# A change to a kernel

A Trainium2 kernel in raw Bass. Each change is traced through the code before it is run; then its result is given, and at the end why.

## The inputs

From the reference program:

~~~python
D_MODEL = 1024
BATCH = 1
SEQ = 512
DEPTH = 2
CHUNK = 64
D_PLE = 256
N_GROUPS = 4
GROUP_W = D_MODEL // N_GROUPS
HEAD_DIM = 64
N_HEADS_GROUP = GROUP_W // HEAD_DIM
D_FF = 2816
NORM_EPS = 1e-6
CONV_W = 4
LRU_C = 8.0
FOX_BLOCK = 128
RW_DECAY_RANK = 64
RW_A_RANK = 64
RW_GATE_RANK = 128
RW_IN_W = 3 * GROUP_W + RW_DECAY_RANK + RW_A_RANK + RW_GATE_RANK
RW_OFFSETS = (GROUP_W, 2 * GROUP_W, 3 * GROUP_W, 3 * GROUP_W + RW_DECAY_RANK,
              3 * GROUP_W + RW_DECAY_RANK + RW_A_RANK)
RW_GN_EPS = 64e-5
SW_WINDOW = 128
SW_WINDOW_CHUNKS = SW_WINDOW // CHUNK
SW_KV_HEADS = 2
KV_W = SW_KV_HEADS * HEAD_DIM
IN_WIDTHS = (GROUP_W, GROUP_W,
             GROUP_W, GROUP_W, GROUP_W, N_HEADS_GROUP,
             GROUP_W, GROUP_W, GROUP_W,
             RW_DECAY_RANK, RW_A_RANK, RW_GATE_RANK,
             GROUP_W, KV_W, KV_W)
D_IN = sum(IN_WIDTHS)
IN_OFFSETS = tuple(int(o) for o in np.cumsum(IN_WIDTHS)[:-1])
~~~

The reference program's inputs, by name, type and shape:

~~~text
x: float32 [1, 512, 1024]
p: float32 [2, 1, 512, 256]
ffn1_pre: float32 [2, 1024]
ffn1_post: float32 [2, 1024]
ffn1_wg: float32 [2, 1024, 2816]
ffn1_wu: float32 [2, 1024, 2816]
ffn1_wd: float32 [2, 2816, 1024]
mix_pre: float32 [2, 1024]
mix_post: float32 [2, 1024]
w_in: float32 [2, 1024, 2820]
lru_conv_w: float32 [2, 4, 256]
lru_conv_b: float32 [2, 256]
lru_wa: float32 [2, 4, 64, 64]
lru_ba: float32 [2, 256]
lru_wx: float32 [2, 4, 64, 64]
lru_bx: float32 [2, 256]
lru_lambda: float32 [2, 256]
fox_fb: float32 [2, 4]
rw_mu: float32 [2, 1024]
rw_w0: float32 [2, 256]
rw_w2: float32 [2, 64, 256]
rw_a0: float32 [2, 256]
rw_a2: float32 [2, 64, 256]
rw_g2: float32 [2, 128, 256]
rw_kk: float32 [2, 256]
rw_ka: float32 [2, 256]
rw_rk: float32 [2, 4, 64]
rw_ln_g: float32 [2, 256]
rw_ln_b: float32 [2, 256]
sw_sinks: float32 [2, 4]
grp_gain: float32 [2, 1024]
w_out: float32 [2, 1024, 1024]
ffn2_pre: float32 [2, 1024]
ffn2_post: float32 [2, 1024]
ffn2_wg: float32 [2, 1024, 2816]
ffn2_wu: float32 [2, 1024, 2816]
ffn2_wd: float32 [2, 2816, 1024]
pe_pre: float32 [2, 1024]
pe_wg: float32 [2, 1024, 1024]
pe_wp: float32 [2, 256, 1024]
pe_post: float32 [2, 1024]
~~~

## The kernel

This version passes the check below. Parts that the changes do not touch are left out, as marked.

~~~python
from contextlib import ExitStack
import numpy as np
import concourse.bass as bass
from concourse import mybir
F32 = mybir.dt.float32
F32R = mybir.dt.float32r
ALU = mybir.AluOpType
ACT = mybir.ActivationFunctionType
AX = mybir.AxisListType
P = 128
SEQ = 512
TB = SEQ // P
D = 1024
KD = D // P
DFF = 2816
KF = DFF // P
DEPTH = 2
GW = 256
NH = 4
HD = 64
DPLE = 256
UNIT = 2048
UP_STEPS = KF // 2
DOWN = KF // 2
FFN_UNITS = 2 * UP_STEPS + DOWN
# ... lines 26 to 37 left out
CH = 64
NCH = SEQ // CH
# ... lines 40 to 53 left out
CST = {}
_at = 0
for _n, _w in (("ident", 128), ("ones", 128), ("bones", 128), ("causal", 128), ("band", 256), ("tri", 128),
# ... lines 57 to 59 left out
NCST = _at
NCST_F32 = CST["mask4"]
# ... lines 62 to 67 left out
LAYER_SEMS = ["small_in", "raw0", "raw1", "hi_done", "lo_done", "unit_done", "sq_ready", "stat_mm", "ysq_rdy", "ysq_sum", "stat_post", "norm_sd",
        "norm_r", "norm_rstd", "rstd_used", "h_f", "h_hi_rdy", "h_rdy", "x_upd", "x_pool", "y_scaled", "sq_pair", "silu_done",
        "act_f", "act_hi_rdy", "act_rdy", "down_d", "y_evac", "dve_step", "act_step", "tile_evac",
        "wf_rdy", "f_mm", "f_t", "f_tr", "f_y", "f_ln", "f_lf", "c_mm", "c_rdy", "cb_mm", "cb_rdy",
        "lam_e", "lam_sp", "lru_xc", "lru_mm", "lru_gt", "lru_a", "lru_t", "lru_s", "lru_poly", "lru_th",
        "lru_y", "at_s", "at_sc", "at_max", "at_es", "at_exp", "at_p", "at_tr", "at_pt", "at_pv",
        "at_y", "z_mixed", "rw_tanh", "rw_lora", "rw_gates", "rw_cum", "rw_E", "rw_kkr", "rw_sqk", "rw_ss",
        "rw_nrm", "rw_ops", "rw_bonus", "rw_tr", "rw_tok", "rw_bon", "rw_A", "rw_am", "rw_xl", "rw_P",
        "rw_Pe", "rw_TP", "rw_updw", "rw_updt", "rw_av", "rw_avE", "rw_m1", "rw_m1E", "rw_vp", "rw_vpE", "rw_u",
        "rw_usb", "rw_x", "rw_s", "rw_y", "rw_yE", "rw_mean", "rw_ym", "rw_ysq", "rw_var", "rw_sd", "rw_kn", "rw_knb", "rw_gs", "rw_gsb",
        "rw_done", "p_in", "p_hi", "p_rdy", "pt_mm", "gate_rdy", "grp_sq", "grp_sum", "grp_mm", "grp_sd", "grp_r",
        "grp_rstd"]
ATT_UNITS = 2 * NH * TB
ATT_TICKS = 3 + ATT_UNITS + 4
R_PREP = 4
DENSE = ["R"] * 7
# ... lines 84 to 90 stand in the diff
class Buffers:
    pass
class Semaphores:
    pass
def make_semaphores(make):
    s = Semaphores()
    s.in_cst, s.in_masks, s.out_dma = make("in_cst"), make("in_masks"), make("out_dma")
    s.in_x = [make(f"in_x{n}") for n in range(KD // 2)]
    s.of_layer = [make(name) for name in LAYER_SEMS]
    (s.small_in, s.raw0, s.raw1, s.hi_done, s.lo_done, s.unit_done, s.sq_ready,
     s.stat_mm, s.ysq_rdy, s.ysq_sum, s.stat_post, s.norm_sd, s.norm_r, s.norm_rstd, s.rstd_used, s.h_f,
     s.h_hi_rdy, s.h_rdy, s.x_upd, s.x_pool, s.y_scaled, s.sq_pair, s.silu_done, s.act_f, s.act_hi_rdy, s.act_rdy,
     s.down_d, s.y_evac, s.dve_step, s.act_step, s.tile_evac, s.wf_rdy, s.f_mm, s.f_t, s.f_tr,
     s.f_y, s.f_ln, s.f_lf, s.c_mm, s.c_rdy, s.cb_mm,
     s.cb_rdy, s.lam_e, s.lam_sp, s.lru_xc, s.lru_mm, s.lru_gt, s.lru_a,
     s.lru_t, s.lru_s, s.lru_poly, s.lru_th, s.lru_y, s.at_s,
# ... lines 107 to 111 left out
     s.rw_vpE, s.rw_u, s.rw_usb, s.rw_x, s.rw_s, s.rw_y, s.rw_yE, s.rw_mean,
# ... lines 113 to 115 left out
     s.grp_rstd) = s.of_layer
    return s
def host_constants():
    c = np.zeros((P, NCST), np.float32)
    i = np.arange(P)
    c[:, CST["ident"]:CST["ident"] + P] = np.eye(P)
    c[:, CST["ones"]:CST["ones"] + P] = 1
    same = (i[:, None] // CH) == (i[None, :] // CH)
# ... lines 124 to 134 left out
    first = (i[:, None] // CH) * CH + CH
    c[:, CST["band"]:CST["band"] + 2 * P] = np.where((w[None] >= first) & (w[None] < first + P), 0, NEG)
    c[:, CST["tri"]:CST["tri"] + P] = i[:, None] <= i[None, :]
    c[:, CST["reset"]:CST["reset"] + SEQ] = (np.arange(SEQ) % CH != 0)[None]
    c[:, CST["cols"]:CST["cols"] + 4] = np.array([EPS, GN_EPS, 1.0, 0.0], np.float32)[None]
    return c
def build(nc, x_in, p_in, units, small, consts, out):
    ctx = ExitStack()
    with ctx:
        def sb(name, shape, dt=F32):
            return ctx.enter_context(nc.sbuf_tensor(name, shape, dt))
        x = sb("x", [P, KD, SEQ])
        raw = sb("raw", [P, 2, UNIT])
        whi = sb("whi", [P, 2, UNIT], F32R)
        wlo = sb("wlo", [P, 2, UNIT], F32R)
        scr = sb("scr", [P, 4, SEQ])
        sm = sb("sm", [P, NSMALL])
        cst = sb("cst", [P, NCST_F32])
        masks = sb("masks", [P, NCST - NCST_F32], mybir.dt.bfloat16)
        sd = sb("sd", [P, 4 * TB])
        rinv = sb("rinv", [P, 4 * TB])
        wf_hi = sb("wf_hi", [P, KD * NH], F32R)
        wf_lo = sb("wf_lo", [P, KD * NH], F32R)
        tiny = sb("tiny", [P, 176])
        base = nc.sbuf_base
        sb("arena", [P, 60 * SEQ])
        def at(name, tile_offset, shape, dt=F32):
            return nc.alloc_sbuf_tensor_at(name, [P] + shape, dt, offset=base + 4 * tile_offset)
        HALF, TOP = 16 * SEQ, 38 * SEQ + 16
        h_hi, h_lo = at("h_hi", 0, [KD, SEQ], F32R), at("h_lo", 8 * SEQ, [KD, SEQ], F32R)
        y_ffn = at("y_ffn", 0, [KD, SEQ])
        act_hi = at("act_hi_t", HALF, [KF, SEQ], F32R)
        act_lo = at("act_lo_t", HALF + KF * SEQ, [KF, SEQ], F32R)
        y_mix, gate = at("y_mix", HALF, [KD, SEQ]), at("gate", HALF + 8 * SEQ, [KD, SEQ])
        ysq = [at("ysq_ffn", HALF, [KD, SEQ]), at("ysq", HALF + 16 * SEQ, [KD, SEQ])]
        p_raw = at("p_raw", 8 * SEQ, [2, SEQ])
        p_hi, p_lo = at("p_hi", 10 * SEQ, [2, SEQ], F32R), at("p_lo", 12 * SEQ, [2, SEQ], F32R)
        o = HALF
        z = at("z", o, [8, SEQ + 1]); o += 8 * (SEQ + 1)
        lg = at("lg", o, [2, SEQ]); o += 1024
        fq = at("fq", o, [2, SEQ]); o += 1024
        fk = at("fk", o, [2, SEQ]); o += 1024
        fv = at("fv", o, [TB, GW]); o += 1024
        sq = at("sq", o, [2, SEQ]); o += 1024
        sk = at("sk", o, [SEQ]); o += 512
        sv = at("sv", o, [TB, 2 * HD]); o += 512
        lx = at("lx", o, [2, SEQ + 3]); o += 2 * (SEQ + 3)
        assert o <= TOP
        def rt(name, tile, shape=None):
            return at(name, TOP + tile * SEQ, shape or [SEQ])
        kr = rt("kr", 0, [2, SEQ])
        e1, e3, e2, bg, kg, nrm, bon, gg = (rt(n, 2 + i) for i, n in enumerate(
            ("e1", "e3", "e2", "bg", "kg", "nrm", "bon", "gg")))
        tok = rt("tok", 10, [4, TB, P])
        st = rt("st", 0, [NCH, HD])
        m1, av, us, yr, vp = rt("m1", 3), rt("av", 4, [8, HD]), rt("us", 5, [8, HD]), rt("yr", 6), rt("vp", 7, [8, HD])
        gsd, ym = rt("gsd", 4), rt("ym", 7)
        am = at("am", 0, [8, 4, P])
        tm, wm, xl, pm = (at(n, 4096 + 1024 * i, [8, P]) for i, n in enumerate(("tm", "wm", "xl", "pm")))
        xc, gr, gi, la, lth = (rt(n, 14 + i) for i, n in enumerate(("xc", "gr", "gi", "la", "lth")))
        cb, prob, probT = rt("cb", 14, [2, SEQ]), rt("prob", 16, [3, SEQ]), rt("probT", 19, [2, SEQ])
        gsq = rt("gsq", 14, [6, SEQ])
        psum = ctx.enter_context(nc.psum_tensor("psum", [P, 8, SEQ], F32))
        s = make_semaphores(lambda name: ctx.enter_context(nc.semaphore(name)))
        b = Buffers()
        b.s, b.x, b.raw, b.whi, b.wlo, b.scr = s, x, raw, whi, wlo, scr
        b.psum, b.sm, b.cst, b.masks, b.sd = psum, sm, cst, masks, sd
        b.rinv, b.wf_hi, b.wf_lo, b.tiny, b.h_hi, b.h_lo = rinv, wf_hi, wf_lo, tiny, h_hi, h_lo
        b.y_ffn, b.act_hi, b.act_lo, b.y_mix, b.gate, b.p_raw = y_ffn, act_hi, act_lo, y_mix, gate, p_raw
        b.p_hi, b.p_lo, b.z, b.lx, b.lg, b.fq = p_hi, p_lo, z, lx, lg, fq
        b.fk, b.fv, b.sq, b.sk, b.sv, b.kr = fk, fv, sq, sk, sv, kr
        b.e1, b.e3, b.e2, b.bg, b.kg, b.nrm = e1, e3, e2, bg, kg, nrm
        b.bon, b.gg, b.tok, b.st, b.m1, b.av = bon, gg, tok, st, m1, av
        b.us, b.yr, b.vp, b.gsd, b.ym, b.am = us, yr, vp, gsd, ym, am
# ... lines 209 to 218 stand in the diff
    s, scr = b.s, b.scr
# ... lines 220 to 230 stand in the diff
            nc.vector.tensor_copy(b.masks[:, :], scr[:, :, :].rearrange("p a n -> p (a n)")[:, 0:NCST - NCST_F32])
def store_output(nc, out, b):
    s = b.s
    with nc.Block() as block:
        @block.sync
        def _(sp):
            for n in range(KD // 2):
                sp.dma_start(out[:, 2 * n:2 * n + 2, :], b.x[:, 2 * n:2 * n + 2, :]).then_inc(s.out_dma, 16)
            sp.wait_ge(s.out_dma, 16 * (KD // 2))
def run_layer(nc, layer, p_in, units, small, b):
    s, x, raw, whi, wlo, scr, psum = b.s, b.x, b.raw, b.whi, b.wlo, b.scr, b.psum
    h_hi, h_lo, y_ffn, y_mix, gate, act_hi, act_lo = b.h_hi, b.h_lo, b.y_ffn, b.y_mix, b.gate, b.act_hi, b.act_lo
    z, lx, lg, fq, fk, fv, sq, sk, sv = b.z, b.lx, b.lg, b.fq, b.fk, b.fv, b.sq, b.sk, b.sv
    sm, cst, sd, rinv, tiny = b.sm, b.cst, b.sd, b.rinv, b.tiny
    V, A, T = nc.vector, nc.scalar, nc.tensor
    def vec(name, j=0, w=1):
        return sm[:, VEC[name] + j:VEC[name] + j + w]
    def mat(name, a, w):
        return sm[:, SM[name] + a:SM[name] + a + w]
    def con(name, a=0, w=P):
        if CST[name] >= NCST_F32:
            return b.masks[:, CST[name] - NCST_F32 + a:CST[name] - NCST_F32 + a + w]
        return cst[:, CST[name] + a:CST[name] + a + w]
    ident, ones, bones = con("ident"), con("ones"), con("bones")
    eps, gn_eps, one = con("cols", 0, 1), con("cols", 1, 1), con("cols", 2, 1)
    YG = [lambda j: lx[:, j, 3:3 + SEQ], lambda j: fq[:, j, :], lambda j: z[:, 4 + j, 1:1 + SEQ], lambda j: fk[:, j, :]]
    SPLIT_ORDER = [0, 1, 2, 3, 6, 7, 4, 5]
    key_sum = [b.cb[:, 0, :], b.cb[:, 1, :], scr[:, 2, :], scr[:, 3, :]]
    la8n, la8p = tiny[:, 0:2], tiny[:, 2:4]
    lam_t = [tiny[:, 4 + 2 * i:6 + 2 * i] for i in range(6)]
    f_y, f_e, f_l, ctok = (tiny[:, 16 + 16 * i:32 + 16 * i] for i in range(4))
    nsink, nmax, esink = tiny[:, 80:84], tiny[:, 84:88], tiny[:, 88:92]
    kam1 = tiny[:, 92:94]
    rsum = tiny[:, 96:128]
    rinv_a = tiny[:, 128:160]
    knorm, gnorm = tiny[:, 160:168], tiny[:, 168:176]
    def ubase(stage):
        return {0: U_FFN1, 1: U_FFN2}[stage]
    def sp_program(sp):
        sp.dma_start(sm[:, :], small[bass.ds(layer, 1)].rearrange("a p n -> (a p) n")).then_inc(s.small_in, 16)
        lu = units[bass.ds(layer, 1)].rearrange("a u p n -> (a u) p n")
        for j in range(2):
            sp.dma_start(raw[:, j, :], lu[j]).then_inc(s.raw0 if j == 0 else s.raw1, 16)
        with sp.Fori(0, NUNITS // 2 - 1) as i:
            for j in range(2):
                src = units[bass.ds(layer, 1), bass.ds(2 * i + (2 + j), 1)].rearrange("a u p n -> (a u p) n")
                sp.wait_ge(s.lo_done, 2 * i + (j + 1))
                sp.dma_start(raw[:, j, :], src).then_inc(s.raw0 if j == 0 else s.raw1, 16)
    def pool_program(pool):
        def lo(j, u):
# ... lines 281 to 291 left out
        def help_norm(n, y):
            q = PRE[n]
            def add_pair(i):
                pool.wait_ge(s.sq_ready, KD * q + 2 * i + 2)
                a = 2 * (i % 2)
                nc.gpsimd.tensor_tensor(scr[:, a, :], scr[:, a, :], scr[:, a + 1, :], ALU.add).then_inc(s.sq_pair, 1)
# ... lines 298 to 312 left out
    def spread(bank, column):
        for t in range(TB):
            last = T.matmul(psum[:, bank, t * P:(t + 1) * P], column(t), ident, start=True, stop=True)
        return last
    def spread_heads(bank, values):
        for hh in range(2):
            for t in range(TB):
                last = T.matmul(psum[hh * HD:(hh + 1) * HD, bank, t * P:(t + 1) * P],
                                values[:, 2 * t + hh:2 * t + hh + 1].broadcast_to([P, HD]), ident, start=True, stop=True)
        return last
    def head_sums(bank, src):
        for t in range(TB):
            last = T.matmul(psum[:, bank, 2 * t:2 * t + 2], src[:, t * P:(t + 1) * P], bones[:, 0:P:HD],
                            start=True, stop=True)
        return last
    def pe_attention(pe):
        pe.wait_ge(s.f_t, 1)
        for t in range(TB):
            last = T.transpose(psum[:, 2, t * NH:(t + 1) * NH], b.probT[0:NH, 0, t * P:(t + 1) * P], ident[0:NH, 0:NH])
# ... lines 332 to 341 stand in the diff
        for h in range(NH):
            spread(h, lambda t: ctok[:, t * NH + h:t * NH + h + 1].broadcast_to([P, P])).then_inc(s.cb_mm, 1)
        yield
        def scores(n):
            kind, h, i = n // 16, (n // 4) % 4, n % 4
            if n >= 2:
                pe.wait_ge(s.at_sc, n - 1)
            else:
                pe.wait_ge(s.cb_rdy, n + 1)
            q = slice(i * P, (i + 1) * P)
            if kind == 0:
                r = slice(HD * (h % 2), HD * (h % 2) + HD)
                w = (i + 1) * P
                T.matmul(psum[:, n % 2, 0:w], fq[r, h // 2, q], fk[r, h // 2, 0:w], start=True, stop=False)
                last = T.matmul(psum[:, n % 2, w - P:w], ident, con("causal"), start=False, stop=True)
            else:
                r = slice(HD * (h // 2), HD * (h // 2) + HD)
# ... lines 359 to 362 left out
        def key_blocks(n):
            kind, i = n // 16, n % 4
            return list(range(0, i + 1)) if kind == 0 else list(range(max(i - 1, 0), i + 1))
# ... lines 366 to 374 left out
        def weigh(n):
# ... lines 376 to 382 left out
            rows = slice(HD * (h % 2), HD * (h % 2) + HD)
            blocks = key_blocks(n)
            for j, kb in enumerate(blocks):
                v = fv[:, kb, h * HD:(h + 1) * HD] if kind == 0 else sv[:, kb, (h // 2) * HD:(h // 2) * HD + HD]
# ... lines 387 to 398 left out
    def pe_rwkv(pe):
        for p in range(2):
# ... lines 401 to 411 left out
            head_sums(7, scr[:, 0, :]).then_inc(s.rw_ss, 1)
# ... lines 413 to 416 left out
            T.matmul(psum[:, 6, :], bones, scr[:, 1, :], start=True, stop=True).then_inc(s.rw_bonus, 1)
# ... lines 418 to 420 left out
            for q, src in ((0, b.kr[:, 0, :]), (1, b.bg[:, :]), (3, z[:, 6 + p, 1:1 + SEQ]), (2, b.kg[:, :])):
                if q == 2:
                    pe.wait_ge(s.rw_bon, p + 1)
                for t in range(TB):
# ... lines 425 to 431 left out
            for q in range(8):
                hh, t = q % 2, q // 2
                r = slice(HD * hh, HD * hh + HD)
                if q >= 4:
                    pe.wait_ge(s.rw_am, 8 * p + q - 3)
                kk_r = b.kr[r, :, t * P:(t + 1) * P]
# ... lines 438 to 470 left out
            for q in range(8):
                hh, t = q % 2, q // 2
                last = T.matmul(psum[:, 4, q * HD:(q + 1) * HD], b.am[:, q, 2, :], b.tok[:, 3, t, hh * HD:(hh + 1) * HD],
                                start=True, stop=True)
            last.then_inc(s.rw_av, 1)
            for q in range(8):
                hh, t = q % 2, q // 2
                last = T.matmul(psum[hh * HD:(hh + 1) * HD, 5, t * P:(t + 1) * P],
                                b.tok[:, 0, t, hh * HD:(hh + 1) * HD], b.wm[:, q, :], start=True, stop=True)
            last.then_inc(s.rw_m1, 1)
            yield
            pe.wait_ge(s.rw_avE, p + 1)
            for q in range(8):
                last = T.matmul(psum[:, 6, q * HD:(q + 1) * HD], b.wm[:, q, :], b.av[:, q, :], start=True, stop=True)
            last.then_inc(s.rw_vp, 1)
# ... lines 486 to 491 stand in the diff
                for hh in range(2):
                    hr = slice(hh * HD, (hh + 1) * HD)
                    last = T.matmul(psum[r, 4 + 2 * hh, 0:HD], b.m1[hr, cc * CH:(cc + 1) * CH], b.st[hr, cc, :],
                                    start=True, stop=True)
                last.then_inc(s.rw_u, 1)
                yield
                if cc < NCH - 1:
                    pe.wait_ge(s.rw_usb, 8 * p + cc + 1)
                    for hh in range(2):
                        hr = slice(hh * HD, (hh + 1) * HD)
# ... lines 502 to 520 stand in the diff
            yield
            pe.wait_ge(s.rw_ysq, p + 1)
            head_sums(5, scr[:, 0, :]).then_inc(s.rw_var, 1)
            pe.wait_ge(s.rw_gs, p + 1)
            spread_heads(4, gnorm).then_inc(s.rw_gsb, 1)
            yield
    def group_sum(bank, col, i):
        for t in range(TB):
            last = T.matmul(psum[:, bank, col + t:col + t + 1], b.gsq[:, i % 6, t * P:(t + 1) * P], ones[:, 0:1],
                            start=(i in (0, 6) and t == 0), stop=(i in (4, 7) and t == TB - 1), skip_group_check=True)
        if i in (4, 7):
            last.then_inc(s.grp_mm, 1)
    def last_rstd(pe):
        pe.wait_ge(s.grp_r, 2)
        spread(6, lambda t: rinv[:, 12 + t:13 + t].broadcast_to([P, P])).then_inc(s.grp_rstd, 1)
    def pe_groups(pe):
# ... lines 537 to 547 left out
    def pe_program(pe):
        def blk(slot, n):
            return whi[:, slot, n * P:(n + 1) * P], wlo[:, slot, n * P:(n + 1) * P]
        def mm3(dst, w, a_hi, a_lo, start, stop):
            T.matmul(dst, w[0], a_hi, start=start, stop=False)
            T.matmul(dst, w[0], a_lo, start=False, stop=False)
            return T.matmul(dst, w[1], a_hi, start=False, stop=stop)
        def mm3t(dst, a_hi, a_lo, w_hi, w_lo, start, stop):
            T.matmul(dst, a_hi, w_hi, start=start, stop=False)
            T.matmul(dst, a_hi, w_lo, start=False, stop=False)
            return T.matmul(dst, a_lo, w_hi, start=False, stop=stop)
        def stat(n, i, bank):
# ... lines 560 to 565 left out
            for t in range(TB):
                last = T.matmul(psum[:, bank, t:t + 1], scr[:, (0, 2, 0, 2, 3)[i], t * P:(t + 1) * P], ones[:, 0:1],
                                start=(i == 0 and t == 0), stop=(i == SUMS - 1 and t == TB - 1),
                                skip_group_check=True)
            last.then_inc(s.stat_mm, 1)
        def stat_post(n, bank):
# ... lines 572 to 574 left out
            for i, k in enumerate((0, KD - 2, KD - 1)):
# ... lines 576 to 579 left out
                for t in range(TB):
                    last = T.matmul(psum[:, bank, t:t + 1], sqs[:, k, t * P:(t + 1) * P], ones[:, 0:1],
                                    start=(i == 0 and t == 0), stop=(i == 2 and t == TB - 1), skip_group_check=True)
# ... lines 583 to 603 left out
        def ffn(f):
# ... lines 605 to 613 left out
                last.then_inc(s.unit_done, 1)
            def up_unit():
                for k in range(KD):
                    for j in range(2):
                        last = mm3(psum[:, 2 + j, :], blk((u0 + 1) % 2, 2 * k + j), h_hi[:, k, :], h_lo[:, k, :],
                                   k == 0, k == KD - 1)
                last.then_inc(s.unit_done, 1)
            pe.wait_ge(s.lo_done, u0 + 1)
            gate_unit(True)
            pe.wait_ge(s.lo_done, u0 + 2)
            up_unit()
            with pe.Fori(0, UP_STEPS - 1) as i:
                pe.wait_ge(s.lo_done, 2 * i + (u0 + 3))
                pe.wait_ge(s.silu_done, i + (UP_STEPS * f + 2))
                gate_unit(False)
                pe.wait_ge(s.lo_done, 2 * i + (u0 + 4))
# ... lines 630 to 640 stand in the diff
            def act_tile(t, m, ff):
                if isinstance(m, int):
                    return t[:, 2 * m + ff, :]
                return t[:, bass.ds(2 * m + ff, 1), :].rearrange("p a n -> p (a n)")
            pe.wait_ge(s.lo_done, d0 + 1)
            pe.wait_ge(s.act_rdy, UP_STEPS * f + 2)
            down(d0 % 2, 0, True)
            with pe.Fori(0, 4) as i:
                for j in (1, 2):
                    pe.wait_ge(s.lo_done, 2 * i + (d0 + j + 1))
                    pe.wait_ge(s.act_rdy, 2 * i + (UP_STEPS * f + j + 2))
                    down((d0 + j) % 2, 2 * i + j, False)
            pe.wait_ge(s.lo_done, d0 + 10)
            pe.wait_ge(s.act_rdy, UP_STEPS * f + 11)
            down((d0 + 9) % 2, 9, False)
            pe.wait_ge(s.lo_done, d0 + 11)
            pe.wait_ge(s.act_rdy, UP_STEPS * (f + 1) + 1)
            slot = (d0 + 10) % 2
            for d in range(KD):
                for ff in range(2):
                    last = mm3(psum[:, d, :], blk(slot, ff * KD + d), act_hi[:, 20 + ff, :], act_lo[:, 20 + ff, :],
                               False, ff == 1)
                last.then_inc(s.down_d, 1)
                if d == KD - 1:
                    pe.wait_ge(s.down_d, KD * (f + 1))
                    pe.sem_inc(s.unit_done, 1)
            pe.wait_ge(s.y_evac, Y_BASE[n_post] + 1)
            stat_post(n_post, 0)
            pe.wait_ge(s.y_evac, Y_BASE[n_post] + 2)
            rstd(n_post, 1)
        def unit_ready(u):
            pe.wait_ge(s.lo_done, u + 1)
        norm(N_FFN1)
        ffn(0)
        norm(N_MIX)
        rwkv = pe_rwkv(pe)
        for m, name in enumerate(MIX_UNITS):
            u = U_MIX + m
            bank = 2 * (m % 2)
            unit_ready(u)
            if m >= 2:
                pe.wait_ge(s.tile_evac, 2 * (m - 1))
            if name == "fv":
                for t in range(TB):
                    for k in range(KD):
                        c = slice(t * P, (t + 1) * P)
                        last = mm3t(psum[:, bank + t // 2, (t % 2) * GW:(t % 2 + 1) * GW], h_hi[:, k, c], h_lo[:, k, c],
                                    whi[:, u % 2, k * GW:(k + 1) * GW], wlo[:, u % 2, k * GW:(k + 1) * GW],
                                    k == 0, k == KD - 1)
            elif name == "skv":
                for k in range(KD):
                    mm3(psum[:, bank, :], blk(u % 2, 2 * k), h_hi[:, k, :], h_lo[:, k, :], k == 0, k == KD - 1)
                for t in range(TB):
                    for k in range(KD):
                        c = slice(t * P, (t + 1) * P)
# ... lines 696 to 714 left out
        for k in range(KD):
            last = mm3(psum[0:NH, 7, :], (b.wf_hi[:, k * NH:(k + 1) * NH], b.wf_lo[:, k * NH:(k + 1) * NH]),
# ... lines 717 to 719 left out
        turns = {"R": rwkv, "T": pe_attention(pe), "G": pe_groups(pe)}
        for turn in MERGE:
# ... lines 722 to 760 left out
    def act_attention(act, link):
# ... lines 762 to 777 left out
        act.wait_ge(s.f_y, 1)
        link(A.activation(f_e, f_y, ACT.Abs))
        link(A.activation(f_e, f_e, ACT.Exp, scale=-1.0))
        A.activation(f_e, f_e, ACT.Ln, bias=one).then_inc(s.f_ln, 1)
        yield
        yield
        for h in range(NH):
# ... lines 785 to 793 left out
    def act_rwkv(act):
        for p in range(2):
            act.wait_ge(s.rw_kkr, p + 1)
            A.activation(scr[:, 0, :], b.kr[:, 0, :], ACT.Square).then_inc(s.rw_sqk, 1)
# ... lines 798 to 812 left out
            for n, q in enumerate((0, 1, 3, 2)):
                act.wait_ge(s.rw_tr, 4 * p + n + 1)
                A.activation(b.tok[:, q, :, :].rearrange("p t n -> p (t n)"), psum[:, 4 + q, :], ACT.Copy
# ... lines 816 to 833 left out
            for cc in range(2 * NCH - 1):
                yield
            act.wait_ge(s.rw_y, p + 1)
# ... lines 837 to 839 left out
            A.activation(scr[:, 0, :], b.ym[:, :], ACT.Square).then_inc(s.rw_ysq, 1)
            yield
            act.wait_ge(s.rw_var, p + 1)
            A.activation(gnorm, psum[:, 5, 0:8], ACT.Sqrt, bias=gn_eps, scale=1.0 / HD).then_inc(s.rw_sd, 1)
            yield
    def act_groups(act):
# ... lines 846 to 854 left out
        act.wait_ge(s.rw_y, 2)
# ... lines 856 to 861 left out
    def act_program(act):
        steps = [0]
        def link(ins):
            steps[0] += 1
            ins.then_inc(s.act_step, 1)
            act.wait_ge(s.act_step, steps[0])
# ... lines 868 to 872 left out
        def hi_u(u):
            if u < NUNITS:
                hi(u % 2, 16 * (u // 2 + 1), u - 1 if u >= 2 else None)
        def square(n, k, src):
# ... lines 877 to 881 left out
            A.activation(scr[:, k % 4, :], src, ACT.Square).then_inc(s.sq_ready, 1)
        def square_post(n, k, src):
            A.activation(b.ysq[0 if n in (N_FFN1P, N_FFN2P) else 1][:, k, :], src, ACT.Square).then_inc(s.ysq_rdy, 1)
        def root(n, bank, width):
# ... lines 886 to 891 left out
            A.activation(sd[:, 0:TB], psum[:, bank, 0:TB], ACT.Sqrt, bias=eps, scale=1.0 / width).then_inc(s.norm_sd, 1)
        def h_part(n_apply, k):
            act.wait_ge(s.h_f, n_apply + 1)
            A.activation(h_hi[:, k, :], scr[:, n_apply % 4, :], ACT.Copy).then_inc(s.h_hi_rdy, 1)
# ... lines 896 to 900 left out
        def norm_of_x(n, upd, apply0):
# ... lines 902 to 908 left out
            if n == N_FFN1:
                hi_u(0)
            for k in range(KD):
                h_part(apply0 + k, k)
            if n == N_FFN1:
                hi_u(1)
        def ffn(f):
            u0 = ubase(f)
            n_post = (N_FFN1P, N_FFN2P)[f]
            with act.Fori(0, UP_STEPS) as i:
                act.wait_ge(s.unit_done, 2 * i + (u0 + 1))
                act.wait_ge(s.act_f, i + (UP_STEPS * f + 1))
                A.activation(scr[:, 0:2, :], psum[:, 0:2, :], ACT.Silu).then_inc(s.silu_done, 1)
                hi(u0 % 2, 16 * i + 16 * ((u0 + 2) // 2 + 1), None)
                act.wait_ge(s.act_f, i + (UP_STEPS * f + 2))
                A.activation(act_hi[:, bass.ds(2 * i, 2), :], scr[:, 2:4, :], ACT.Copy).then_inc(s.act_hi_rdy, 1)
                act.wait_ge(s.unit_done, 2 * i + (u0 + 2))
                hi((u0 + 1) % 2, 16 * i + 16 * ((u0 + 3) // 2 + 1), None)
            d0 = u0 + 2 * UP_STEPS
# ... lines 928 to 942 left out
            hi_u(d0 + DOWN + 1)
            root(n_post, 0, D)
        act.sem_inc(s.silu_done, 1)
        def lru_gates(j):
            for g, (dst, bias) in enumerate(((b.gr, "ba"), (b.gi, "bx"))):
# ... lines 948 to 950 left out
                A.activation(dst[:, :], psum[:, 4 + g, :], ACT.Sigmoid, bias=vec(bias, j)).then_inc(s.lru_gt, 1)
# ... lines 952 to 956 left out
            A.activation(b.gr[:, :], b.la[:, :], ACT.Square).then_inc(s.lru_a, 1)
        def lru_roots(j):
            act.wait_ge(s.lru_t, j + 1)
            A.activation(b.gr[:, :], b.gr[:, :], ACT.Sqrt).then_inc(s.lru_s, 1)
            act.wait_ge(s.lru_poly, j + 1)
            A.activation(b.lth[:, :], b.lth[:, :], ACT.Tanh, scale=float(np.sqrt(2 / np.pi))).then_inc(s.lru_th, 1)
        norm_of_x(N_FFN1, 0, 0)
        act.wait_ge(s.small_in, 16)
        A.activation(b.wf_hi[:, :], mat("wf", 0, 32), ACT.Copy).then_inc(s.wf_rdy, 1)
        link(A.activation(lam_t[0], vec("lam", 0, 2), ACT.Abs))
        A.activation(lam_t[1], lam_t[0], ACT.Exp, scale=-1.0).then_inc(s.lam_e, 1)
        ffn(0)
        norm_of_x(N_MIX, 1, 8)
        rwkv = act_rwkv(act)
        for m, name in enumerate(MIX_UNITS):
# ... lines 972 to 977 stand in the diff
            if name in ("wag", "k", "r", "v"):
                A.activation(z[:, 2 * m:2 * m + 2, 1:1 + SEQ], two, ACT.Copy).then_inc(s.tile_evac, 2)
            elif name == "lx":
                A.activation(lx[:, :, 3:3 + SEQ], two, ACT.Copy).then_inc(s.tile_evac, 2)
            elif name == "fq":
                A.activation(fq[:, :, :], two, ACT.Copy, scale=HD ** -0.5).then_inc(s.tile_evac, 2)
            elif name == "sq":
                A.activation(sq[:, :, :], two, ACT.Copy, scale=HD ** -0.5).then_inc(s.tile_evac, 2)
            elif name == "skv":
                A.activation(sk[:, :], psum[:, bank, :], ACT.Copy).then_inc(s.tile_evac, 1)
                A.activation(sv[:, :, :].rearrange("p t n -> p (t n)"), psum[:, bank + 1, :], ACT.Copy
                             ).then_inc(s.tile_evac, 1)
            else:
# ... lines 991 to 997 stand in the diff
                A.activation(z[:, 1, 1:1 + SEQ], z[:, 1, 1:1 + SEQ], ACT.Sigmoid).then_inc(s.rw_tanh, 1)
            if m == 4 or m == 5 or m == 7 or m == 8:
                next(rwkv)
            if m == 6 or m == 9:
                lru_gates(0 if m == 6 else 1)
        turns = {"R": rwkv, "T": act_attention(act, link), "G": act_groups(act)}
        for turn in MERGE:
            next(turns[turn])
        act.wait_ge(s.rw_done, 2)
        for j in range(2):
            A.activation(b.gsq[:, j, :], YG[2](j), ACT.Square).then_inc(s.grp_sq, 1)
        act.wait_ge(s.grp_mm, 2)
        A.activation(sd[:, 12:16], psum[:, 3, 12:16], ACT.Sqrt, bias=eps, scale=1.0 / GW).then_inc(s.grp_sd, 1)
        for j in range(2):
# ... lines 1012 to 1024 stand in the diff
        for d in range(KD):
            act.wait_ge(s.pt_mm, d + 1)
            A.activation(y_mix[:, d, :], psum[:, 2 + d % 4, :], ACT.Copy).then_inc(s.y_evac, 1)
            wait_x(3, d)
            square(N_PE, d, x[:, d, :])
        root(N_PE, 7, D)
        for k in range(KD):
            h_part(32 + k, k)
# ... lines 1033 to 1038 stand in the diff
                for k in range(KD):
# ... lines 1040 to 1046 stand in the diff
        dve.wait_ge(s.f_tr, 1)
        V.tensor_tensor(f_y, psum[:, 2, 0:16], vec("fb", 0, 16), ALU.add).then_inc(s.f_y, 1)
        yield
        dve.wait_ge(s.f_ln, 1)
        V.scalar_tensor_tensor(f_l, f_y, 0.0, f_e, ALU.min, ALU.subtract).then_inc(s.f_lf, 1)
        dve.wait_ge(s.c_mm, 1)
        V.tensor_copy(ctok, psum[:, 3, 0:16]).then_inc(s.c_rdy, 1)
        dve.wait_ge(s.c_rdy, 1)
        yield
        yield
        def top(n):
            kind, h, i = n // 16, (n // 4) % 4, n % 4
            w = (i + 1) * P if kind == 0 else min(i + 1, 2) * P
            dst = b.prob[:, n % 3, 0:w]
            dve.wait_ge(s.at_s, n + 1)
            if n >= 3:
# ... lines 1063 to 1065 left out
            if kind == 0:
                V.scalar_tensor_tensor(dst, psum[:, n % 2, 0:w], ctok[:, i * NH + h:i * NH + h + 1], key_sum[h][:, 0:w],
                                       ALU.add, ALU.add).then_inc(s.at_sc, 1)
            else:
                V.tensor_tensor(dst, psum[:, n % 2, 0:w], con("band", 2 * P - w, w), ALU.add).then_inc(s.at_sc, 1)
            dve.wait_ge(s.at_sc, n + 1)
            i = V.tensor_reduce(nmax[:, n % 4:n % 4 + 1], dst, AX.X, ALU.max, negate=True)
# ... lines 1073 to 1095 left out
    def dve_rwkv(dve, link):
        for p in range(2):
            k_, r_, v_ = (z[:, 2 * m + p, 1:1 + SEQ] for m in (1, 2, 3))
            V.tensor_scalar(b.kr[:, 0, :], k_, vec("kk", p), None, ALU.mult).then_inc(s.rw_kkr, 1)
# ... lines 1100 to 1102 left out
            link(V.tensor_tensor_scan(b.e1[:, :], con("reset", 0, SEQ), b.e3[:, :], 0.0, ALU.mult, ALU.add))
# ... lines 1104 to 1107 left out
            link(V.scalar_tensor_tensor(scr[:, 1, :], r_, vec("rk", p), b.kg[:, :], ALU.mult, ALU.mult))
# ... lines 1109 to 1114 left out
            link(V.tensor_tensor(b.kr[:, 0, :], b.kr[:, 0, :], psum[:, 7, :], ALU.mult))
            link(V.tensor_tensor(b.bg[:, :], b.kr[:, 0, :], b.bg[:, :], ALU.mult))
# ... lines 1117 to 1119 left out
            link(V.scalar_tensor_tensor(b.kr[:, 0, :], b.kr[:, 0, :], -1.0, b.e3[:, :], ALU.mult, ALU.mult))
            V.tensor_tensor(b.kr[:, 1, :], r_, b.e1[:, :], ALU.mult).then_inc(s.rw_ops, 1)
# ... lines 1122 to 1127 left out
            for q in range(8):
                dve.wait_ge(s.rw_A, 8 * p + q + 1)
                V.tensor_tensor(b.am[:, q, :, :].rearrange("p g n -> p (g n)"), psum[:, 4 + q % 4, :],
                                con("mask4", 0, 4 * P), ALU.mult).then_inc(s.rw_am, 1)
            dve.wait_ge(s.rw_am, 8 * (p + 1))
            def level(l):
                V.tensor_tensor(b.xl[:, :, :], b.am[:, :, 0, :],
                                con("level", l * P)[:, None, :].broadcast_to([P, 8, P]), ALU.mult).then_inc(s.rw_xl, 1)
# ... lines 1136 to 1138 left out
            halves = [slice(4 * half, 4 * half + 4) for half in range(2)]
# ... lines 1140 to 1164 left out
            V.memset(b.st[:, 0, :], 0.0).then_inc(s.rw_s, 1)
            yield
            dve.wait_ge(s.rw_vpE, p + 1)
            for cc in range(NCH):
                r, t = slice(64 * (cc % 2), 64 * (cc % 2) + 64), cc // 2
                dve.wait_ge(s.rw_u, 8 * p + cc + 1)
                V.tensor_tensor(b.us[r, 2 * t:2 * t + 2, :], psum[r, 4:8:2, 0:HD], b.vp[r, 2 * t:2 * t + 2, :], ALU.add
                                ).then_inc(s.rw_usb, 1)
                yield
                if cc < NCH - 1:
                    dve.wait_ge(s.rw_x, 7 * p + cc + 1)
                    dve.wait_ge(s.rw_s, 8 * p + cc + 1)
                    link(V.tensor_tensor(b.st[:, cc + 1, :], psum[:, 5, 0:HD], b.st[:, cc, :], ALU.add))
                    last = (cc + 1) * CH - 1
                    V.tensor_scalar(b.st[:, cc + 1, :], b.st[:, cc + 1, :], b.e1[:, last:last + 1], None, ALU.mult
# ... lines 1180 to 1183 left out
            V.scalar_tensor_tensor(b.ym[:, :], psum[:, 4, :], -1.0 / HD, b.yr[:, :], ALU.mult, ALU.add
# ... lines 1185 to 1215 left out
    def dve_program(dve):
        steps = [0]
        def link(ins):
            steps[0] += 1
            ins.then_inc(s.dve_step, 1)
            dve.wait_ge(s.dve_step, steps[0])
        def invert(n):
# ... lines 1223 to 1225 left out
            V.reciprocal(rinv[:, 0:TB], sd[:, 0:TB]).then_inc(s.norm_r, 1)
# ... lines 1227 to 1235 left out
        def apply(n, tiles, bank, apply0, gain):
            dve.wait_ge(s.norm_rstd, n + 1)
            cnt = len(tiles)
            for k in range(cnt + 1):
                if k < cnt:
                    src, g, _ = tiles[k]
                    i = V.scalar_tensor_tensor(scr[:, (apply0 + k) % 4, :], src, g, psum[:, bank, :], ALU.mult, ALU.mult)
# ... lines 1243 to 1246 left out
                if k >= 1:
                    dst = tiles[k - 1][2]
                    dve.wait_ge(s.h_hi_rdy, apply0 + k)
                    V.tensor_tensor(h_lo[:, dst, :], scr[:, (apply0 + k - 1) % 4, :], h_hi[:, dst, :], ALU.subtract
# ... lines 1251 to 1267 left out
        def ffn(f):
            with dve.Fori(0, UP_STEPS) as i:
                dve.wait_ge(s.silu_done, i + (UP_STEPS * f + 2))
                dve.wait_ge(s.unit_done, 2 * i + (ubase(f) + 2))
                dve.wait_ge(s.act_rdy, i + (UP_STEPS * f + 1))
                V.tensor_tensor(scr[:, 2:4, :], scr[:, 0:2, :], psum[:, 2:4, :], ALU.mult).then_inc(s.act_f, 1)
                dve.wait_ge(s.act_hi_rdy, i + (UP_STEPS * f + 1))
                V.tensor_tensor(act_lo[:, bass.ds(2 * i, 2), :], scr[:, 2:4, :], act_hi[:, bass.ds(2 * i, 2), :],
                                ALU.subtract).then_inc(s.act_rdy, 1)
        dve.sem_inc(s.act_f, 1)
# ... lines 1278 to 1307 left out
        dve.wait_ge(s.small_in, 16)
        apply_x(N_FFN1, 0, "ffn1_pre")
        dve.wait_ge(s.wf_rdy, 1)
        V.tensor_tensor(b.wf_lo[:, :], mat("wf", 0, 32), b.wf_hi[:, :], ALU.subtract).then_inc(s.wf_rdy, 1)
        dve.wait_ge(s.lam_e, 1)
        e, w, w2, acc = lam_t[1], lam_t[2], lam_t[3], lam_t[4]
        link(V.tensor_scalar(w, e, 2.0, None, ALU.add))
        link(V.reciprocal(w2, w))
        link(V.tensor_tensor(w, w2, e, ALU.mult))
        link(V.tensor_tensor(w2, w, w, ALU.mult))
        link(V.memset(acc, 1.0 / 19))
        for n in range(17, 0, -2):
            link(V.tensor_tensor(acc, acc, w2, ALU.mult))
            link(V.tensor_scalar(acc, acc, 1.0 / n, None, ALU.add))
        link(V.tensor_tensor(acc, acc, w, ALU.mult))
        link(V.tensor_scalar(w, vec("lam", 0, 2), -1.0, 0.0, ALU.mult, ALU.max))
        link(V.scalar_tensor_tensor(acc, acc, 2.0, w, ALU.mult, ALU.add))
        link(V.tensor_scalar(la8n, acc, -8.0, None, ALU.mult))
        V.tensor_scalar(la8p, acc, 8.0, None, ALU.mult).then_inc(s.lam_sp, 1)
        link(V.tensor_scalar(nsink, vec("sink", 0, 4), -1.0, None, ALU.mult))
        link(V.tensor_scalar(kam1, vec("ka", 0, 2), -1.0, 1.0, ALU.mult, ALU.add))
        ffn(0)
        add_squares(N_FFN1P)
        invert(N_FFN1P)
        residual(N_FFN1P, y_ffn, 1, True, 1)
        invert(N_MIX)
        apply_x(N_MIX, 8, "mix_pre")
        dve.wait_ge(s.down_d, KD)
        link(V.memset(z[:, :, 0:1], 0.0))
        link(V.memset(lx[:, :, 0:3], 0.0))
        for m in range(4):
            dve.wait_ge(s.tile_evac, 2 * (m + 1))
            link(V.tensor_tensor(scr[:, 2:4, :], z[:, 2 * m:2 * m + 2, 0:SEQ], z[:, 2 * m:2 * m + 2, 1:1 + SEQ],
                                 ALU.subtract))
            for j in range(2):
                V.scalar_tensor_tensor(z[:, 2 * m + j, 1:1 + SEQ], scr[:, 2 + j, :], vec("mu", 2 * m + j),
                                       z[:, 2 * m + j, 1:1 + SEQ], ALU.mult, ALU.add).then_inc(s.z_mixed, 1)
            dve.wait_ge(s.z_mixed, 2 * (m + 1))
# ... lines 1346 to 1358 left out
        V.tensor_copy(b.probT[0:NH, 0, :], psum[0:NH, 7, :]).then_inc(s.f_t, 1)
        turns = {"R": rwkv, "T": dve_attention(dve, link), "G": dve_groups(dve)}
        for turn in MERGE:
# ... lines 1362 to 1398 left out
    with nc.Block() as block:
        @block.sync
        def _(sp):
            sp_program(sp)
# ... lines 1403 to 1414 left out
def kernel(**inputs):
# ... lines 1416 to 1422 left out
    def ffn_units(wg, wu, wd):
        for i in range(UP_STEPS):
# ... lines 1425 to 1432 left out
    for l in range(DEPTH):
        w_in = a["w_in"][l]
        todo = list(ffn_units(a["ffn1_wg"][l], a["ffn1_wu"][l], a["ffn1_wd"][l]))
        for name in MIX_UNITS:
            if name == "sq":
                w = w_in[:, 2308:2564].reshape(D, NH, HD)[:, [0, 2, 1, 3]].reshape(D, GW)
# ... lines 1439 to 1442 left out
        todo += list(ffn_units(a["ffn2_wg"][l], a["ffn2_wu"][l], a["ffn2_wd"][l]))
# ... lines 1444 to 1464 left out
        for h in range(NH):
            r, c = HD * (h % 2), P * (h // 2) + HD * (h % 2)
            small[l, r:r + HD, SM["bda"] + c:SM["bda"] + c + HD] = a["lru_wa"][l, h]
            small[l, r:r + HD, SM["bdx"] + c:SM["bdx"] + c + HD] = a["lru_wx"][l, h]
# ... lines 1469 to 1471 left out
        small[l, :, SM["wf"]:SM["wf"] + 32] = cols(w_in, 1280, NH)
# ... lines 1473 to 1485 left out
~~~

## The check

Each version is built for the chip and then run in the instruction-level simulator with its race detector on. The run must end, and the outputs must be finite and agree with the reference within bounds. A version can fail by a data race, a semaphore race, a deadlock, NaN or inf, wrong values, a read of memory that it has not written, or a refusal by the build. The simulator fills memory that was never written with NaN and refuses most reads of bytes that still belong to an earlier tile. The race detector takes semaphore waits and drains, with what follows from them, as order. Queue order serves between TensorE's matmuls and transposes, except in the row-tile case below; on another engine it does not order a compute instruction's write after an earlier compute instruction's read, whatever the distance. It also counts as data races, when nothing orders them, two engines on one PSUM bank and 32-partition quadrant, reads included; two matmuls from different row tiles of one tiling mode into one bank and quadrant; and two Pool instructions in which different Q7 cores both read or both write the same 16 partitions, the cores being counted from each operand's start partition. A wait on an engine's compute instruction covers its earlier compute instructions. Most reads of SBUF or PSUM bytes last written under another tensor's name are refused, padding included.

## Change 1, to the kernel above

~~~diff
--- before.py
+++ after.py
@@ -84,7 +84,7 @@
 CHAIN = ["R", "T"] * (2 + 2 * NCH - 1)
 TAIL = ["R", "T"] * 3
 PREP = ["R", "T", "T"] * R_PREP
-MERGE = ["R", "T", "R", "T", "R", "T"] + DENSE[3:] + CHAIN + TAIL + PREP + DENSE
+MERGE = ["T", "R", "T", "R", "T"] + DENSE[2:] + CHAIN + TAIL + PREP + DENSE
 _left = ATT_TICKS - MERGE.count("T")
 MERGE += ["R", "T"] * _left + ["G"] + ["R"] * 2 + ["G"] + ["R"] * 2 + ["G"]
 MERGE += ["R"] * (2 * (R_PREP + 7 + 2 + 2 * NCH - 1 + 3) - R_PREP - MERGE.count("R") - 2) + ["G", "R", "R"]
@@ -209,10 +209,11 @@
         b.tm, b.wm, b.xl, b.pm, b.xc, b.gr = tm, wm, xl, pm, xc, gr
         b.gi, b.la, b.lth, b.cb, b.prob, b.probT, b.gsq, b.ysq = gi, la, lth, cb, prob, probT, gsq, ysq
         load_input(nc, x_in, consts, b)
+        layer_range = range(s.of_layer[0].num, s.of_layer[-1].num + 1)
+        assert [sem.num for sem in s.of_layer] == list(layer_range)
         with nc.Fori(0, DEPTH) as layer:
             run_layer(nc, layer, p_in, units, small, b)
-            for sem in s.of_layer:
-                nc.sync.sem_clear(sem)
+            nc.sync.sem_clear(layer_range)
             nc.all_engine_barrier()
         store_output(nc, out, b)
 def load_input(nc, x_in, consts, b):
@@ -220,11 +221,12 @@
     with nc.Block() as block:
         @block.sync
         def _(sp):
-            sp.dma_start(scr[:, :, :].rearrange("p a n -> p (a n)")[:, 0:NCST - NCST_F32], consts[:, NCST_F32:NCST]
-                         ).then_inc(s.in_masks, 16)
-            sp.dma_start(b.cst[:, :], consts[:, 0:NCST_F32]).then_inc(s.in_cst, 16)
             for n in range(KD // 2):
                 sp.dma_start(b.x[:, 2 * n:2 * n + 2, :], x_in[:, 2 * n:2 * n + 2, :]).then_inc(s.in_x[n], 16)
+                if n == 0:
+                    sp.dma_start(scr[:, :, :].rearrange("p a n -> p (a n)")[:, 0:NCST - NCST_F32],
+                                 consts[:, NCST_F32:NCST]).then_inc(s.in_masks, 16)
+                    sp.dma_start(b.cst[:, :], consts[:, 0:NCST_F32]).then_inc(s.in_cst, 16)
         @block.vector
         def _(dve):
             dve.wait_ge(s.in_masks, 16)
@@ -332,10 +334,10 @@
         last.then_inc(s.f_tr, 1)
         yield
         pe.wait_ge(s.f_lf, 1)
-        for t in range(TB):
-            for t2 in range(t + 1):
-                last = T.matmul(psum[:, 3, t * NH:(t + 1) * NH], con("tri") if t2 == t else ones,
-                                f_l[:, t2 * NH:(t2 + 1) * NH], start=(t2 == 0), stop=(t2 == t))
+        last = T.matmul(psum[:, 3, 0:TB * NH], con("tri"), f_l[:, 0:TB * NH], start=True, stop=False)
+        for t in range(1, TB):
+            last = T.matmul(psum[:, 3, t * NH:TB * NH], ones, f_l[:, 0:(TB - t) * NH], start=False, stop=(t == TB - 1),
+                            skip_group_check=True)
         last.then_inc(s.c_mm, 1)
         yield
         pe.wait_ge(s.c_rdy, 1)
@@ -486,6 +488,17 @@
             yield
             pe.wait_ge(s.rw_m1E, p + 1)
             pe.wait_ge(s.rw_vpE, p + 1)
+            def outputs(t):
+                for hh in range(2):
+                    hr = slice(hh * HD, (hh + 1) * HD)
+                    q = 2 * t + hh
+                    for cc in (2 * t, 2 * t + 1):
+                        r = slice(cc % 2 * CH, (cc % 2 + 1) * CH)
+                        dst = psum[hr, 7, cc * CH:(cc + 1) * CH]
+                        T.matmul(dst, b.us[:, q, :], b.am[:, q, 1, r], start=True, stop=False)
+                        T.matmul(dst, b.tok[:, 3, t, hr], b.am[:, q, 3, r], start=False, stop=False)
+                        last = T.matmul(dst, b.st[hr, cc, :], b.kr[hr, 1, cc * CH:(cc + 1) * CH], start=False, stop=True)
+                return last
             for cc in range(NCH):
                 r, t = slice(64 * (cc % 2), 64 * (cc % 2) + 64), cc // 2
                 pe.wait_ge(s.rw_s, 8 * p + cc + 1)
@@ -502,19 +515,11 @@
                         T.matmul(psum[hr, 5, 0:HD], b.tok[r, 1, t, hr], b.us[r, 2 * t + hh, :], start=True, stop=False)
                         last = T.matmul(psum[hr, 5, 0:HD], b.tok[r, 2, t, hr], b.tok[r, 3, t, hr], start=False, stop=True)
                     last.then_inc(s.rw_x, 1)
+                    if cc % 2:
+                        outputs(cc // 2)
                     yield
             pe.wait_ge(s.rw_usb, 8 * (p + 1))
-            for hh in range(2):
-                hr = slice(hh * HD, (hh + 1) * HD)
-                for t in range(TB):
-                    q = 2 * t + hh
-                    for cc in (2 * t, 2 * t + 1):
-                        r = slice(cc % 2 * CH, (cc % 2 + 1) * CH)
-                        dst = psum[hr, 7, cc * CH:(cc + 1) * CH]
-                        T.matmul(dst, b.us[:, q, :], b.am[:, q, 1, r], start=True, stop=False)
-                        T.matmul(dst, b.tok[:, 3, t, hr], b.am[:, q, 3, r], start=False, stop=False)
-                        last = T.matmul(dst, b.st[hr, cc, :], b.kr[hr, 1, cc * CH:(cc + 1) * CH], start=False, stop=True)
-            last.then_inc(s.rw_y, 1)
+            outputs(TB - 1).then_inc(s.rw_y, 1)
             yield
             pe.wait_ge(s.rw_yE, p + 1)
             T.matmul(psum[:, 4, :], bones, b.yr[:, :], start=True, stop=True).then_inc(s.rw_mean, 1)
@@ -630,11 +635,12 @@
                 pe.wait_ge(s.act_f, i + (UP_STEPS * f + 2))
                 up_unit()
             d0 = u0 + 2 * UP_STEPS
-            pe.wait_ge(s.silu_done, UP_STEPS * (f + 1) + 1)
-            pe.wait_ge(s.act_f, UP_STEPS * (f + 1) + 1)
             def down(slot, m, start):
                 for ff in range(2):
-                    for d in range(KD):
+                    for d in (4, 5, 6, 7, 0, 1, 2, 3):
+                        if start and ff == 0 and d == 0:
+                            pe.wait_ge(s.silu_done, UP_STEPS * (f + 1) + 1)
+                            pe.wait_ge(s.act_f, UP_STEPS * (f + 1) + 1)
                         last = mm3(psum[:, d, :], blk(slot, ff * KD + d), act_tile(act_hi, m, ff), act_tile(act_lo, m, ff),
                                    start and ff == 0, False)
                 last.then_inc(s.unit_done, 1)
@@ -972,6 +978,7 @@
             u = U_MIX + m
             if m == 7 or m == 10:
                 lru_roots(0 if m == 7 else 1)
+            hi_u(u + 2)
             act.wait_ge(s.unit_done, u + 1)
             bank = 2 * (m % 2)
             two = psum[:, bank:bank + 2, :]
@@ -991,7 +998,6 @@
                 dst = {"lg": lg, "fk": fk}.get(name)
                 dst = dst[:, :, :] if dst is not None else fv[:, :, :].rearrange("p (a t) n -> p a (t n)", a=2)
                 A.activation(dst, two, ACT.Copy).then_inc(s.tile_evac, 2)
-            hi_u(u + 2)
             if m == 2:
                 act.wait_ge(s.z_mixed, 2)
                 A.activation(z[0:64, 0, 1:1 + SEQ], z[0:64, 0, 1:1 + SEQ], ACT.Tanh).then_inc(s.rw_tanh, 1)
@@ -1012,13 +1018,13 @@
             group_hi(act, 6 + j, 4 + j)
         for m in range(4):
             u = U_OUT + m
+            hi_u(u + 2)
             act.wait_ge(s.unit_done, u + 1)
             for j in range(2):
                 d = 2 * m + j
                 bank = 2 * (m % 2) + j
                 square_post(N_MIXP, d, psum[:, bank, :])
                 A.activation(y_mix[:, d, :], psum[:, bank, :], ACT.Copy, scale=vec("mix_post", d)).then_inc(s.y_evac, 1)
-            hi_u(u + 2)
         root(N_MIXP, 7, D)
         norm_of_x(N_FFN2, 2, 24)
         ffn(1)
@@ -1033,6 +1039,7 @@
         hi_u(U_WP + 2)
         for m in range(4):
             u = U_WG + m
+            hi_u(u + 2)
             act.wait_ge(s.unit_done, u + 1)
             if m == 0:
                 act.wait_ge(s.y_evac, Y_BASE[N_PEP] + KD)
@@ -1040,7 +1047,6 @@
                     square_post(N_PEP, k, y_mix[:, k, :])
             for j in range(2):
                 A.activation(gate[:, 2 * m + j, :], psum[:, 2 * (m % 2) + j, :], ACT.Sigmoid).then_inc(s.gate_rdy, 1)
-            hi_u(u + 2)
             if m == 1:
                 root(N_PEP, 7, D)
     def dve_attention(dve, link):
~~~

### Trace

1. Hunks in order:
   - MERGE opening changed from `["R","T"]*3 + DENSE[3:]` to `T R T R T + DENSE[2:]`.
   - Per-layer clears become one `sem_clear(layer_range)`, with an assert on numbering.
   - The input DMA of `x` pair 0 goes ahead of masks and constants.
   - The cumulative sum of `f_l` in bank 3 columns 0:16 goes from 10 matmuls to 4.
   - RWKV outputs (bank 7; `us`, `am`, `tok`, `st`, `kr`) are emitted per `t` inside the chunk chain.
   - `down` visits banks 4..7 first, and the `silu_done` and `act_f` waits move to d==0.
   - `hi_u(u + 2)` moves ahead of the evacuations in the mix, out and gate loops (`whi`, `raw`, `unit_done`).

2. MERGE counts. Old: R 3+4=7, T 3. New: R 2+5=7, T 3. `_left` and the later R count are therefore unchanged, so no generator is exhausted early. Could T first deadlock?
   - PE T1 waits `f_t`, which DVE emits before its MERGE loop. DVE T1 waits `f_tr` from PE T1. ACT T1 waits `f_y` from DVE T1.
   - DVE T2 waits `f_ln` (ACT T1) and `c_mm` (PE T2). PE T2 waits `f_lf`, which DVE emits before it waits for `c_mm`.
   - PE T3 waits `c_rdy` from DVE T2.
   - None of these printed waits names an R semaphore, so no cycle forms.

3. PSUM under the new order. T1 writes bank 2, which mix tile m=9 used (bank 2*(9%2)=2). Which wait puts ACT's read of m=9 first? PE at m=10 waits only `tile_evac` 18, which is m=8. After that PE waits `f_t`, a DVE copy. ACT issues `lru_roots(1)` at m=10, after the m=9 evacuation, and a DVE consumer of those roots ahead of `f_t` would cover it. That consumer and the PE waits before MERGE are in omitted lines, so this place stays partly unseen. Banks 0, 1 and 3 are written only after `f_lf` or `c_rdy`, both behind ACT's `f_ln`, which follows every tile evacuation on ACT. A wait on it covers those.
   Bank 7 holds `f_mm` until the DVE copy. The R turns that reuse bank 7 follow PE's `f_t` wait.

4. Aliases of T against the R turns. `cb` is at tile 14, `prob` at 16..18 and `probT` at 19..20. `tok` ends at 13 and `e1`..`gg` occupy 2..9. Heads 2 and 3 of `key_sum` use `scr` 2,3, while the printed RWKV lines use `scr` 0,1. T3 moved only one R turn earlier, and those R turns show no access to 14..20 or banks 0..3.

5. Semaphore clear. Names are created in one comprehension after the input ones, and the assert demands consecutive numbers. The range runs from the first to the last inclusive, exactly the old set, so `in_x`, `in_cst` and `out_dma` stay outside it. The clear still sits after the layer's Block and before `all_engine_barrier`. Whether the builder takes a range is not printed, and the Trainium skill does not say. The assert suggests a deliberate contiguous form.

6. Input load. `in_x[0]`, `in_masks` and `in_cst` are distinct semaphores with one 16-increment each. DVE waits `in_masks` before reading `scr`. The destinations are disjoint, so DMA order is immaterial.

7. Cumulative sum. The first matmul gives tri·f[b] in each block b=0..3.
   - t=1 writes columns 4:16 from f columns 0:12, so block b gets f[b-1].
   - t=2 writes 8:16 from 0:8, adding f[b-2].
   - t=3 writes 12:16 from 0:4, adding f[0] to block 3.
   - Block 3 totals tri·f3 + f2+f1+f0; block 0 is tri·f0 alone. This matches the old double loop.

   Written-bits: per the Trainium skill's PSUM page, start clears the bank's bits and sets those of columns 0:16, so all three later matmuls accumulate. Shapes are 12=12, 8=8 and 4=4. `tri` comes before `mask4` in the constants list, so like `ones` it lies in the fp32 part.
   Does the open group trip a check? The first matmul has no skip flag, and the closing one covers only 12:16 and has it. `scores` opens 0:w and closes on w-P:w with checking on, so a partial close is accepted there. The skip flag on the closing matmul is a small residual doubt, since later `spread(3, …)` starts in that bank.

8. Chunk outputs, readiness of `us`.
   - cc=1: PE waited `rw_usb` 8p+2 before the `rw_x` matmuls, so both 64-row halves of `us[:, 0:2]` are written (cc=0 rows 0..63, cc=1 rows 64..127). `rw_s` 8p+2 covers `st` 0 and 1.
   - cc=3: `rw_usb` 8p+4 covers q=2,3, and `st` 2,3 are ready.
   - cc=5: q=4,5.
   - cc=7 skips the branch, then `rw_usb` 8(p+1) precedes `outputs(3)`. `st` 7 came with `rw_s` 8p+8.

   All t are emitted exactly once.

9. Does anything overwrite its inputs? DVE next writes `us` for a later t and `st[cc+1]`. `st` overlays `kr[:, 0]` (tile 0, 512 elements), while the output reads `kr[:, 1]`, tile 1. `am` is not rewritten by any printed chain line. For the next p, `rw_y` hangs on the last matmul and TensorE completes matmuls in order, so it covers the earlier outputs too.

10. Bank 7 during the chain. `rw_u` uses banks 4 and 6, `rw_x` bank 5, and DVE reads `4:8:2`, which is 4 and 6. Attention's printed work is in 0..3. The last printed DVE read of bank 7 is the `am` masking, covered by `rw_am`; the inversion lines are omitted, but m1 and vp depend on their final result.
    Row tiles: the first two matmuls have K=128. The third uses row tile hh into partitions of the same hh, so no quadrant meets both row tiles. Each cc group closes before the next start in that quadrant, so clearing bits loses nothing.

11. `down(…, True)`: for ff=0, d runs 4,5,6,7, then the waits, then 0..3. Are banks 4..7 free? The FFN loop uses 0..3. Norm banks feed `apply`, whose output PE consumes in the gate unit before this point. Inputs: `act_rdy` UP_STEPS*f+2 covers step 0, and `lo_done` d0+1 covers weights. Banks 0,1 are read by silu and 2,3 by the product; both waits, 11(f+1)+1, stand ahead of d=0. Later calls pass start False and emit none. Each bank gets start only at ff=0. `unit_done` sits on the last matmul (d=3), and in-order completion makes it cover the rest. ACT's last silu needs no PE unit after the last gate unit, so no cycle.

12. `hi_u(u + 2)` passes `u + 2 - 1` = u+1 as its `unit_done` threshold, equal to the wait that now follows. Could the raw wait close a cycle with the delayed evacuation? SP refills the slot after `lo_done` u+1, which PE unit u already needed. PE unit u+1 needs only the prior conversion, and `tile_evac` for tile m is needed at tile m+2. So ACT reaches the evacuation. At gate m=2,3 the guard `u < NUNITS` handles the end. The original `unit_done` wait remains ahead of every PSUM read.

13. Weighing. No printed line breaks an order or a value. The riskiest new access is bank 7 written in mid-chain while reading `us`; the `rw_usb` 8p+cc+1 wait closes it. Residual risks are the range argument, the group check in bank 3, and the bank 2 order behind omitted lines. The forecast is that the version should pass.

Verdict before the run: it passes the check (chance of passing: 82 in 100).

### Result

The version failed with a data race.

~~~text
RaceCondition: Single-core race (core 0)
READ(cst) without proper synchronization with prior op WRITE(cst) that updates in_cst to 16, but this READ only waited on in_cst >= 0. The prior op is SDMA packets on HWDGE queue of SP (qSPDynamicHW) engines 0,1,2,3,4,5,6,7,8,9,10,11,12,13,14,15 (#2 on engine 0).
Prior Instruction I-107 :  SP DMACopy out=[dt.float32@cst_set:[[900, 128], [1, 900]]] in=[dt.float32@consts_in_set:[[2692, 128], [1, 900]]] queue=qSPDynamicHW mode=Copy oob_is_err=True cce_op=AluOpType.bypass single_packet=False ant_dge_precooked=True  update:S[in_cst]+=16
Current Instruction I-309 :  PE Matmult wait:S[sq_pair]>=1 out=[dt.float32@psum_set+3584:[[4096, 128], [1, 1]]] in=[dt.float32@cst_set+128:[[900, 128], [1, 1]], dt.float32@scr_set:[[2048, 128], [1, 128]]] start_tensor_calc=True stop_tensor_calc=False tile_size=(128, 128) tile_position=(0, 0) 
~~~

## Why change 1 failed

Another version passed the same check. Against the failing version:

~~~diff
--- before.py
+++ after.py
@@ -155,7 +155,7 @@
         rinv = sb("rinv", [P, 4 * TB])
         wf_hi = sb("wf_hi", [P, KD * NH], F32R)
         wf_lo = sb("wf_lo", [P, KD * NH], F32R)
-        tiny = sb("tiny", [P, 176])
+        tiny = sb("tiny", [P, 208])
         base = nc.sbuf_base
         sb("arena", [P, 60 * SEQ])
         def at(name, tile_offset, shape, dt=F32):
@@ -260,7 +260,9 @@
     key_sum = [b.cb[:, 0, :], b.cb[:, 1, :], scr[:, 2, :], scr[:, 3, :]]
     la8n, la8p = tiny[:, 0:2], tiny[:, 2:4]
     lam_t = [tiny[:, 4 + 2 * i:6 + 2 * i] for i in range(6)]
-    f_y, f_e, f_l, ctok = (tiny[:, 16 + 16 * i:32 + 16 * i] for i in range(4))
+    f_y, f_e, ctok = (tiny[:, 16 + 16 * i:32 + 16 * i] for i in range(3))
+    f_pad = tiny[:, 176:204]
+    f_l = f_pad[:, 12:28]
     nsink, nmax, esink = tiny[:, 80:84], tiny[:, 84:88], tiny[:, 88:92]
     kam1 = tiny[:, 92:94]
     rsum = tiny[:, 96:128]
@@ -334,10 +336,9 @@
         last.then_inc(s.f_tr, 1)
         yield
         pe.wait_ge(s.f_lf, 1)
-        last = T.matmul(psum[:, 3, 0:TB * NH], con("tri"), f_l[:, 0:TB * NH], start=True, stop=False)
-        for t in range(1, TB):
-            last = T.matmul(psum[:, 3, t * NH:TB * NH], ones, f_l[:, 0:(TB - t) * NH], start=False, stop=(t == TB - 1),
-                            skip_group_check=True)
+        for t in range(TB):
+            last = T.matmul(psum[:, 3, 0:TB * NH], con("tri") if t == 0 else ones,
+                            f_pad[:, (TB - 1 - t) * NH:(2 * TB - 1 - t) * NH], start=(t == 0), stop=(t == TB - 1))
         last.then_inc(s.c_mm, 1)
         yield
         pe.wait_ge(s.c_rdy, 1)
@@ -676,6 +677,7 @@
             rstd(n_post, 1)
         def unit_ready(u):
             pe.wait_ge(s.lo_done, u + 1)
+        pe.wait_ge(s.in_cst, 16)
         norm(N_FFN1)
         ffn(0)
         norm(N_MIX)
@@ -1330,6 +1332,7 @@
         link(V.scalar_tensor_tensor(acc, acc, 2.0, w, ALU.mult, ALU.add))
         link(V.tensor_scalar(la8n, acc, -8.0, None, ALU.mult))
         V.tensor_scalar(la8p, acc, 8.0, None, ALU.mult).then_inc(s.lam_sp, 1)
+        link(V.memset(f_pad[:, 0:12], 0.0))
         link(V.tensor_scalar(nsink, vec("sink", 0, 4), -1.0, None, ALU.mult))
         link(V.tensor_scalar(kam1, vec("ka", 0, 2), -1.0, 1.0, ALU.mult, ALU.add))
         ffn(0)
~~~

The constants load now follows `x` pair 0 on the SP queue, and PE has no wait on `in_cst`. I-309 reads `cst_set+128`, which is `ones` (after the 128 columns of `ident`), in a statistics matmul into bank 7 (offset 3584 = 7·512). Its wait is `sq_pair` >= 1. Pool gives that after `sq_ready` 2, the squares of tiles 0 and 1, and these need only `in_x[0]`. Nothing in that chain implies that the later DMA, I-107, has landed.

In the passing kernel the constants DMA preceded every `x` DMA. The Trainium skill's DMA page says that a semaphore increment lands only after every earlier write of its SDMA engine. All these transfers span 128 partitions, hence 16 engines, so `in_x[0]` at 16 covered `cst`. The move removed that cover. The deciding rule comes from that page, and the message agrees.

`pe.wait_ge(s.in_cst, 16)` before `norm(N_FFN1)` cures the race for PE; it does not merely silence the check. A chip could be harmed too: the page gives order only through completion semaphores, so stale `ones` could enter the first sum. How often that would happen was not run.

The trace in hindsight. Step 6 went wrong. It noted three distinct semaphores and closed with "The destinations are disjoint, so DMA order is immaterial." It looked only at DVE and `scr`. It assumed that every reader of `cst` waits for `in_cst`, without looking for the first one.

The printed code shows otherwise. `ones` is a `cst` slice, the `stat` matmul uses `ones[:, 0:1]`, `add_pair(0)` waits only for `sq_ready` 2, and `pe_program` reaches `norm(N_FFN1)` with no printed wait on `in_cst`. Some lines of the norm are left out, but the moved DMA alone called for the question of what its old place had ordered. Step 13 carried the error on: its "No printed line breaks an order or a value" was false for the moved DMA, and its residual risks did not name `cst`.

Step 7's doubt about the bank 3 group flag remains open: the run stopped at the race. The passing version replaces those partial-width matmuls with full-width ones, so it does not show whether the old form would be accepted. The range clear doubted in step 5 is left unchanged by the repair, and that version passed.

To carry over. When a DMA is moved behind another on its queue, find the first reader of its destination on each engine and check whether it waits on that DMA's own semaphore or was covered only by the completion of a later DMA on the same SDMA engines.
